# A change to a kernel

A Trainium2 kernel in raw Bass. Each change is traced through the code before it is run; then its result is given, and at the end why.

## The inputs

From the reference program:

~~~python
D_MODEL = 1024
BATCH = 1
SEQ = 1024
DEPTH = 2
DEC_BATCH = 8
DEC_SEQ = 4
PAST_LEN = 4096
PAGE_SIZE = 128
N_MIXERS = 2
N_ATTN_LAYERS = (DEPTH + 1) // 2
N_MLSTM_LAYERS = DEPTH // 2
N_META = 16
EPS = 1e-6
ATT_HEADS = 16
ATT_KV_HEADS = 4
ATT_GROUP = ATT_HEADS // ATT_KV_HEADS
ATT_HEAD_DIM = D_MODEL // ATT_HEADS
WINDOW = 128
ATT_BLOCK = 128
NUM_BUCKETS = 32
MAX_DISTANCE = 128
ML_HEADS = 4
ML_DK = (D_MODEL // 2) // ML_HEADS
ML_DV = D_MODEL // ML_HEADS
ML_CHUNK = 64
GATE_SOFTCAP = 15.0
D_FF = 4 * D_MODEL
kernel_name = "hybrid_swa_sink_mlstm_decoder_step"
~~~

The reference program's inputs, by name, type and shape:

~~~text
x_prompt: float32 [1, 1024, 1024]
x_sample: float32 [8, 4, 1024]
cache_k: float32 [1, 8, 128, 4, 64]
cache_v: float32 [1, 8, 128, 4, 64]
state_C: float32 [1, 8, 4, 128, 256]
state_n: float32 [1, 8, 4, 128]
state_m: float32 [1, 8, 4]
meta_tokens: float32 [16, 1024]
rel_table: float32 [32, 16]
norm_mix: float32 [2, 1024]
norm_mlp: float32 [2, 1024]
attn_w_qkv: float32 [1, 1024, 1536]
attn_q_norm: float32 [1, 64]
attn_k_norm: float32 [1, 64]
attn_sinks: float32 [1, 16]
attn_w_o: float32 [1, 1024, 1024]
mlstm_w_in: float32 [1, 1024, 3072]
mlstm_w_gate: float32 [1, 1024, 8]
mlstm_b_gate: float32 [1, 8]
mlstm_out_norm: float32 [1, 1024]
mlstm_w_out: float32 [1, 1024, 1024]
mlp_w_up: float32 [2, 1024, 4096]
mlp_w_down: float32 [2, 4096, 1024]
~~~

## The kernel

This version passes the check below. Parts that the changes do not touch are left out, as marked.

~~~python
from contextlib import ExitStack
import numpy as np
import concourse.bass as bass
from concourse import mybir
F32 = mybir.dt.float32
F32R = mybir.dt.float32r
ACT = mybir.ActivationFunctionType
ALU = mybir.AluOpType
AX = mybir.AxisListType.X
P = 128
D = 1024
KC = D // P
SEQ, META, NB, NS = 1024, 16, 8, 4
SAMPLE = NB * NS
BLK = 128
NBLK = SEQ // BLK
COL_S = SEQ
COL_M = SEQ + SAMPLE
T = SEQ + SAMPLE + META
TG = 358
TP = 3 * TG
TG1 = COL_M // 3
TILES = NBLK + 1
LAST = SAMPLE + META
EPS = 1e-6
QH, KH, HD, WIN = 16, 4, 64, 128
MH, DK, DV = 4, 128, 256
VH = DV + 1
FF = 4096
SLICES = 8
NEG = -1e30
CAP = 15.0
# ... lines 33 to 35 left out
U_IN = U_MLP0 + 8 * SLICES
# ... lines 37 to 40 left out
N_IN = N_MLP0 + 12 * SLICES
# ... lines 42 to 87 left out
def scan_constant():
    keep = np.ones((MH, TP), np.float32)
# ... lines 90 to 98 left out
CONST_COLS = _n
def build(nc, a, out, scratch):
    with ExitStack() as ctx:
        R0 = 16512
# ... lines 103 to 109 left out
        BUF = 4320
        RC = R4 + 4 * BUF
        def at(name, offset, shape, dt=F32):
            return nc.alloc_sbuf_tensor_at(name, shape, dt, offset=offset)
        x = at("x", R0, [P, KC, TP])
        x_tok = at("x_tok", R1, [P, TILES, D])
        h_hi = at("h_hi", R1, [P, KC, TP], F32R)
        h_lo = at("h_lo", R2, [P, KC, TP], F32R)
# ... lines 118 to 127 left out
        rstd = at("rstd", R4 + 2 * BUF, [P, 3, TG])
# ... lines 129 to 134 left out
        bias = at("bias", R0 + 8608 + 9216, [P, QH, 2 * BLK])
# ... lines 136 to 138 left out
        at_c = RC + (CONST_COLS * 4 + 31) // 32 * 32
        gains = at("gains", at_c, [P, 5, KC])
# ... lines 141 to 147 left out
        gain_of = (0, 2, 1, 3)
        ident = cst[:, slice(*CONST_AT["ident"])]
        ones = cst[:, slice(*CONST_AT["ones"])]
        head_ones = cst[:, slice(*CONST_AT["head_ones"])]
        ps = ctx.enter_context(nc.psum_tensor("ps", [P, 8, 512], F32))
        def grp(ap):
            return ap.rearrange("p (g n) -> p g n", g=3)
        def grp1(ap):
            return ap[:, 0:COL_M].rearrange("p (g n) -> p g n", g=3)
        def rstd1(rows=slice(0, P)):
            return grp1(rstd[rows, :, :].rearrange("p g n -> p (g n)"))
        def sem(name):
            return ctx.enter_context(nc.semaphore(name))
# ... lines 161 to 167 left out
        out_ready = sem("out_ready")
        out_free = sem("out_free")
        norm_sq, norm_acc, norm_summed = sem("norm_sq"), sem("norm_acc"), sem("norm_summed")
        norm_ln, norm_rstd = sem("norm_ln"), sem("norm_rstd")
        norm_hi, norm_lo = sem("norm_hi"), sem("norm_lo")
# ... lines 173 to 209 left out
        def out_banks(n):
            return 3 * (n % 2)
# ... lines 212 to 235 left out
        def pe_unit(pe, u, n, hi, lo, sides=None, first_norm=None, side_at=(2, 4, 6), w=TG):
            pe.wait_ge(w_lo_ready, u + 1)
            if n >= 2:
                pe.wait_ge(out_free, n - 1)
            for k in range(KC):
                if first_norm is not None:
                    pe.wait_ge(norm_lo, KC * first_norm + k + 1)
                if sides and k in side_at:
                    sides(side_at.index(k))
                last = chunk_mms(u % 4, k, 8, slice(0, P), out_banks(n), hi, lo, k, k == 0, k == KC - 1, w)
            last.then_inc(out_ready, 1)
        def norm_cols(m):
            return slice(0, COL_M if m == 3 else TP)
        def norm_act(act, m, f, x, h_hi):
            t = norm_cols(m)
            nc.scalar.activation(h_hi[:, f, t], x[:, f, t], ACT.Copy,
                                 scale=gains[:, gain_of[m], f:f + 1]).then_inc(norm_hi, 1)
# ... lines 253 to 268 left out
        def norm_pe(pe, m, g):
            pe.wait_ge(norm_acc, (KC - 1) * (m + 1))
            if g == 2:
                pe.wait_ge(norm_ln, 3 * m + 1)
            w = TG1 if m == 3 else TG
            nc.tensor.matmul(ps[:, 6 + g % 2, 0:w], ones, acc[:, g * w:g * w + w], start=True, stop=True
                             ).then_inc(norm_summed, 1)
        def norm_rstd_act(act, m):
            r, w = (rstd1(), TG1) if m == 3 else (rstd[:, :, :], TG)
            for g in range(3):
                act.wait_ge(norm_summed, 3 * m + g + 1)
                nc.scalar.activation(r[:, g, :], ps[:, 6 + g % 2, 0:w], ACT.Ln, scale=1.0 / D,
                                     bias=eps[:, 0:1]).then_inc(norm_ln, 1)
            act.wait_ge(norm_ln, 3 * m + 3)
            nc.scalar.activation(r, r, ACT.Exp, scale=-0.5).then_inc(norm_rstd, 1)
        def times_rstd(dst, n, scale=1.0, rows=slice(0, P), w=TG):
# ... lines 285 to 290 left out
        small = []
# ... lines 292 to 322 left out
        def take_x(eng, c, half):
            n = x_rows(c)
            eng.wait_ge(xt_ready, 2 * c + half + 1)
            src = ps[:, (2 * c + half) % 8, :].rearrange("p (f n) -> p f n", f=4)[:, :, 0:n]
            return x[:, 4 * half:4 * half + 4, c * P:c * P + n], src
        def load_qkv(sp, r):
            w = a["attn_w_qkv"][0].rearrange("(k p) n -> p k n", p=P)
            if r >= 2:
                gp, i = (r - 2) // 2, 2 * (r % 2)
                dst = raw_k8[:, r % 2, :, :].rearrange("p k (c g d) -> p k c g d", c=2, g=2)
# ... lines 333 to 355 left out
        def qkv_side_pe(pe, u, g):
# ... lines 357 to 368 left out
            else:
                pe.wait_ge(out_free, u + 1)
                src = vT[u]
# ... lines 372 to 385 left out
        def qkv_side_act(act, u):
            for g in range(3):
# ... lines 388 to 391 left out
                nc.scalar.activation(head_rstd[:, g, :], ps[:, side_bank(3 * u + g), 0:TG], ACT.Ln,
                                     scale=1.0 / HD, bias=eps[:, 0:1]).then_inc(qk_ln, 1)
# ... lines 394 to 414 left out
        def qkv_side_dve(dve, u):
            for g in range(3):
# ... lines 417 to 423 left out
                else:
# ... lines 425 to 428 left out
                    n, tiles = (P, 4) if g < 2 else (LAST, 1)
# ... lines 430 to 456 left out
        def caches_v(sp):
            for i in range(2):
                src = a["cache_k" if i == 0 else "cache_v"][0]
# ... lines 460 to 481 left out
        def line_src(base, dims):
            return bass.AP(scratch["line"].tensor, base, dims)
# ... lines 484 to 525 left out
        def att_scores_pe(pe, n):
# ... lines 527 to 530 left out
            for i in range(2):
                for par in range(2):
                    rows = slice(HD * par, HD * par + HD)
# ... lines 534 to 598 left out
        def att_softmax_dve(dve, n):
# ... lines 600 to 607 left out
            src = ps[0:nq, 2 * (n % 2):2 * (n % 2) + 2, :].rearrange("p b (i s) -> p (b i) s", i=2)
# ... lines 609 to 643 left out
        def att_pT_act(act, n):
# ... lines 645 to 650 left out
            src = ps[:, 4:6, :].rearrange("p b (i c s) -> p (b i) c s", i=2, c=2)
# ... lines 652 to 658 left out
        def o_views(n):
# ... lines 660 to 662 left out
            src = ps[:, 6 + n % 2, 0:2 * BLK].rearrange("p (i s) -> p i s", i=2)[:, :, 0:nq]
            return src, o_hi[:, c:c + 2, qc:qc + nq], o_lo[:, c:c + 2, qc:qc + nq]
        def att_o_dve(dve, n):
            src, hi, lo = o_views(n)
# ... lines 667 to 727 left out
        def spread_dve(dve):
# ... lines 729 to 733 left out
            for gp in range(2):
                for par in range(2):
                    g = 2 * gp + par
                    rows = slice(HD * par, HD * par + HD)
                    dst = q_big[rows, gp, :, 16 * g:16 * g + 16].rearrange("p b (c i) -> p b c i", i=NS)
                    src = q[rows, 4 * gp:4 * gp + 4, COL_S:COL_M].rearrange("p c (b i) -> p b c i", i=NS)
# ... lines 740 to 759 left out
        def sample_bias_pool(pool):
# ... lines 761 to 765 left out
            for b in range(NB):
                pool.wait_ge(sb_built, 2 + b)
                rows = slice(64 * (b % 2), 64 * (b % 2) + 64)
# ... lines 769 to 838 left out
        def sample_o(gp, par):
            rows = slice(HD * par, HD * par + HD)
            src = ps[rows, 6, 256 * gp:256 * gp + 256].rearrange("p (b h c i) -> p b h c i", b=NB, h=2, i=NS)
# ... lines 842 to 844 left out
        def sample_o_act(act):
            act.wait_ge(s_turns, 7)
            for k in range(4):
                src, hi, lo = sample_o(k % 2, k // 2)
                nc.scalar.activation(hi, src, ACT.Copy).then_inc(so_hi, 1)
        def sample_o_dve(dve):
            for k in range(4):
                src, hi, lo = sample_o(k % 2, k // 2)
                dve.wait_ge(so_hi, 2 * (k // 2) + 2)
                nc.vector.tensor_tensor(lo, src, hi.bitcast(F32), ALU.subtract).then_inc(so_lo, 1)
        def add_x_dve(dve, n, f, x, m):
            dve.wait_ge(out_ready, n + 1)
            view, w = (grp1, TG1) if m == 3 else (grp, TG)
            nc.vector.tensor_tensor(view(x[:, f, :]), view(x[:, f, :]), ps[:, out_banks(n):out_banks(n) + 3, 0:w],
                                    ALU.add).then_inc(out_free, 1)
# ... lines 860 to 876 left out
        def wo_pe(pe):
# ... lines 878 to 887 left out
            group_pe(pe, U_WO, N_WO, 2, o_hi, o_lo, TG).then_inc(out_ready, 1)
            group_pe(pe, U_WO + 1, N_WO + 1, 2, o_hi, o_lo, TG).then_inc(out_ready, 1)
            for c in range(2, KC):
                pe_unit(pe, U_WO + c, N_WO + c, o_hi, o_lo)
        def project_act(act, u0, n0, m, x, h_hi):
            for c in range(KC):
                split_hi_static(act, u0 + c + AHEAD)
                act.wait_ge(out_free, n0 + c + 1)
                norm_act(act, m, c, x, h_hi)
        def project_dve(dve, u0, n0, m, x, h_hi, h_lo):
# ... lines 898 to 904 left out
            dve.wait_ge(out_ready, n0 + KC)
            for c in range(KC):
                norm_lo_dve(dve, m, c, x, h_hi, h_lo)
        def mlp_slice_sp(sp, layer, u0, i):
# ... lines 909 to 911 left out
            for j in range(4):
                slot = (r0 + j) % 2
                sp.wait_ge(w_lo_ready, i * 8 + (2 * (r0 + j) - 2))
                if j < 2:
                    src = up[:, :, bass.ds(i * 512 + 256 * j, 256)]
                    sp.dma_start(raw_k8[:, slot, :, :], src).then_inc(raw_in[slot], 16)
                else:
                    src = down[:, bass.ds(i * 4, 4), 512 * (j - 2):512 * (j - 2) + 512]
                    sp.dma_start(raw_k4[:, slot, :, :], src).then_inc(raw_in[slot], 16)
# ... lines 921 to 936 left out
        def mlp_slice_act(act, layer, u0, n0, i, prefetch=8, norm=None):
            ups = 4 * SLICES * layer
            t, _, _ = mlp_cols(layer)
            for j in range(8):
                if j < prefetch:
                    mlp_split_hi(act, u0, n0, i, j)
                if j < 4:
                    act.wait_ge(out_free, i * 12 + (n0 + j + 1))
                    nc.scalar.activation(act_hi[:, j, t], relu[j % 2][:, t], ACT.Square).then_inc(up_done, 1)
                elif norm:
                    for o in (2 * j - 8, 2 * j - 7):
                        act.wait_ge(out_free, i * 12 + (n0 + 5 + o))
# ... lines 949 to 951 left out
        def mlp_slice_dve(dve, layer, u0, n0, i, x, prefetch=8, norm=None):
# ... lines 953 to 955 left out
            for j in range(8):
                if j < prefetch:
                    mlp_split_lo(dve, u0, i, j)
                if j < 4:
                    n = n0 + j
                    dve.wait_ge(out_ready, i * 12 + (n + 1))
                    nc.vector.scalar_tensor_tensor(out=view(relu[j % 2][:, :]),
                                                   in0=ps[:, out_banks(n):out_banks(n) + 3, 0:w], scalar=0.0,
                                                   in1=r, op0=ALU.max, op1=ALU.mult
                                                   ).then_inc(out_free, 1)
                    dve.wait_ge(out_free, i * 12 + (n + 1))
# ... lines 967 to 972 left out
                    nc.vector.tensor_tensor(act_lo[:, j, t], relu_sq[:, t], act_hi[:, j, t].bitcast(F32),
                                            ALU.subtract).then_inc(act_split, 1)
                else:
                    for o in (2 * j - 8, 2 * j - 7):
                        n = n0 + 4 + o
                        dve.wait_ge(out_ready, i * 12 + (n + 1))
                        dve.wait_ge(out_free, i * 12 + (n0 + o - 7))
                        nc.vector.tensor_tensor(view(x[:, o, :]), view(x[:, o, :]),
                                                ps[:, out_banks(n):out_banks(n) + 3, 0:w], ALU.add
                                                ).then_inc(out_free, 1)
# ... lines 983 to 989 left out
        def mlp_slice_pe(pe, layer, u0, n0, i, h_hi, h_lo):
            ups = 4 * SLICES * layer
            _, w, _ = mlp_cols(layer)
            for j in range(8):
# ... lines 994 to 996 left out
                for c in range(1 if j < 4 else 2):
                    o = j if j < 4 else 4 + 2 * (j - 4) + c
                    pe.wait_ge(out_free, i * 12 + (n0 + o - 1))
                    for k in range(deep):
# ... lines 1001 to 1004 left out
                        pass_hi(slot, k, deep, slice(P * c, P * c + P), out_banks(n0 + o), hi, k == 0, w)
                    for k in range(deep):
                        if o == 0:
                            pe.wait_ge(norm_lo, KC * (2 * layer + 1) + k + 1)
                        last = pass_lo(slot, k, deep, slice(P * c, P * c + P), out_banks(n0 + o), lo, k == deep - 1, w)
# ... lines 1010 to 1023 stand in the diff
        qk = at("qk", R3, [P, KC, TP])
        v = at("v", R0, [P, TILES, MH, VH])
        og = at("og", R1, [P, KC, TP])
# ... lines 1027 to 1029 left out
        h_hi2 = at("h_hi2", R0, [P, KC, TP], F32R)
# ... lines 1031 to 1049 left out
        n_cols = at("n_cols", R0 + 34368 + 1536, [P, NB * MH + MH])
        colv = at("colv", at_c + 352, [P, TILES, 2 * MH])
        mlast = at("mlast", at_c + 352 + 288, [P, MH])
        wk0 = at("wk0", at_c + 352 + 320, [P, MH])
        a_sb = at("a_sb", at_c + 352 + 352, [P, 2, MH])
        yst = at("yst", at_c + 352 + 384, [P, 5, MH])
        sc = at("sc", at_c + 352 + 480, [P, 8])
        dec_s = at("dec_s", at_c + 352 + 512, [P, SAMPLE])
        w_s = at("w_s", at_c + 352 + 640, [P, MH, SAMPLE])
# ... lines 1059 to 1080 stand in the diff
         cup_ready, c_new) = (sem(s) for s in (
             "bc_free", "kT_ready", "st_ready", "dm_ready", "decay_ready", "sw_ready", "kts_ready", "qs_ready",
             "num_ready", "dd_step", "sq_ready", "z_ready", "ln_z", "r_ready", "ytok_ready", "yT_ready", "y_ready",
             "yhi_ready", "ylo_ready", "cup_ready", "c_new"))
# ... lines 1085 to 1092 left out
        def gates_pool(pool):
            pool.wait_ge(out_free, N_IN)
            pool.dma_start(scratch["x1"], x[:, :, :]).then_inc(x1_saved, 16)
            pool.wait_ge(x1_saved, 16)
            pool.wait_ge(norm_lo, 3 * KC)
            pool.wait_ge(norm_sq, 3 * KC)
            pool.wait_ge(out_ready, N_IN + 1)
            pool.dma_start(keep[:, :], a["keep"]).then_inc(keep_in, 16)
            pool.dma_start(m0[:, :], a["state_m"][0].rearrange("b h -> h b"),
# ... lines 1102 to 1128 stand in the diff
        def gates_dve(dve):
            dve.wait_ge(out_ready, N_IN + 1)
# ... lines 1131 to 1140 stand in the diff
                step[0] += 1
                ins.then_inc(gate_dve, 1)
                dve.wait_ge(gate_dve, step[0])
            dve.wait_ge(norm_summed, 9)
            do(nc.vector.memset(rows_u[:, :], 0.0))
            do(nc.vector.memset(rows_m[:, :], 0.0))
            dve.wait_ge(x1_saved, 16)
            do(nc.vector.memset(jump[:, :], 0.0))
            do(nc.vector.memset(m_prev[:, COL_M:T], 0.0))
            dve.wait_ge(keep_in, 32)
# ... lines 1151 to 1157 stand in the diff
            do(nc.vector.memset(jump[:, COL_S:COL_M:NS], NEG))
            do(nc.vector.tensor_copy(u_s[:, :], rows_u[0:MH, COL_S:COL_M]))
            do(nc.vector.tensor_tensor(u_s[:, 0:SAMPLE:NS], u_s[:, 0:SAMPLE:NS], m0[:, :], ALU.max))
            do(nc.vector.tensor_tensor_scan(m_rel[:, COL_M:T], jump[:, COL_M:T], rows_u[0:MH, COL_M:T], 0.0,
                                            ALU.add, ALU.max))
            do(nc.vector.tensor_tensor_scan(m_rel[:, 0:SEQ], jump[:, 0:SEQ], rows_u[0:MH, 0:SEQ],
                                            m_rel[:, T - 1:T], ALU.add, ALU.max))
            do(nc.vector.tensor_tensor_scan(m_rel[:, COL_S:COL_M], jump[:, COL_S:COL_M], u_s[:, :], 0.0,
# ... lines 1166 to 1168 left out
            do(nc.vector.tensor_copy(m_prev[:, BLK:SEQ].rearrange("p (c n) -> p c n", n=BLK),
                                     m_abs[:, BLK - 1:SEQ - 1:BLK].unsqueeze(2).to_broadcast([MH, NBLK - 1, BLK])))
            do(nc.vector.tensor_copy(m_prev[:, COL_S:COL_M].rearrange("p (b n) -> p b n", n=NS),
                                     m0[:, :].unsqueeze(2).to_broadcast([MH, NB, NS])))
            do(nc.vector.tensor_tensor(m_prev[:, 0:T], m_prev[:, 0:T], m_rel[:, 0:T], ALU.subtract))
            do(nc.vector.tensor_scalar(rows_m[32:32 + MH, 0:T], m_rel[:, 0:T], -1.0, None, ALU.mult))
            return step[0]
        GATE_STEPS = 21
        def gates_act2(act):
# ... lines 1178 to 1183 stand in the diff
                           allow_slow_non_contiguous=True).then_inc(stored, 16)
            pool.dma_start(out[11][0].rearrange("b h -> h b"), m_abs[:, COL_S + NS - 1:COL_M:NS],
                           allow_slow_non_contiguous=True).then_inc(stored, 16)
        def rows_to_hbm(pool):
            pool.wait_ge(gate_act, 4)
            pool.dma_start(line_src(0, [[TP, MH], [1, T]]), rows_m[32:32 + MH, 0:T]).then_inc(rows_out, 16)
            pool.dma_start(line_src(MH * TP, [[TP, MH], [1, T]]), rows_m[64:64 + MH, 0:T]).then_inc(rows_out, 16)
            pool.dma_start(line_src(2 * MH * TP, [[TP, MH], [1, T]]), rows_u[0:MH, 0:T]).then_inc(rows_out, 16)
            pool.dma_start(line_src(3 * MH * TP, [[TP, MH], [1, T]]), rows_m[96:96 + MH, 0:T]).then_inc(rows_out, 16)
        def mlast_load(sp):
            sp.wait_ge(rows_out, 64)
            sp.wait_ge(out_ready, N_IN + 1)
# ... lines 1196 to 1202 stand in the diff
            sp.dma_start(sc[:, 1:2], line_src(3 * MH * TP + COL_S, cols), allow_slow_non_contiguous=True
                         ).then_inc(s_in, 16)
            sp.dma_start(dec_s[:, :], line_src(COL_S, [[TP, MH], [0, SAMPLE], [1, SAMPLE]])).then_inc(s_in, 16)
            sp.dma_start(w_s[:, :, :], line_src(MH * TP + COL_S, [[0, P], [TP, MH], [1, SAMPLE]])
                         ).then_inc(s_in, 16)
            sp.dma_start(n0_rows[:, :], a["state_n"][0].rearrange("b h k -> (b h) k")).then_inc(s_in, 16)
        def bc_load(pool, c):
            pool.wait_ge(out_ready, N_OUT - 1 if c == 1 else N_OUT)
            if c > 2:
                pool.wait_ge(bc_free, c - 2)
            pool.dma_start(bc[:, (c + 1) % 2, :, :], line_src(BLK * (c - 1), [[0, P], [TP, 2 * MH], [1, BLK]])
# ... lines 1214 to 1242 stand in the diff
                pe.wait_ge(v2_taken, 4 * ((s - 2) // 3) + ((s - 2) % 3 + 1 if (s - 2) % 3 < 2 else 4))
            pe.wait_ge(out_free, N_IN + 1 + 8 + vc + 1)
            for t in range(4 * g, min(4 * g + 4, TILES)):
                n = x_rows(t)
                last = nc.tensor.transpose(ps[0:n, side_bank(s), (t % 4) * P:(t % 4) * P + P],
                                           stage[:, t * P:t * P + n], ident)
            if g == 2:
                h32 = 32 * (vc // 2)
                last = nc.tensor.matmul(ps[h32:h32 + SAMPLE, side_bank(s), P:2 * P], stage[:, COL_S:COL_M], ident,
                                        start=True, stop=True)
            last.then_inc(vt2_ready, 1)
        def s_prep_pe(pe):
            pe.wait_ge(out_free, N_IN + 1 + 8)
# ... lines 1256 to 1268 left out
        def s_decay_act(act):
            act.wait_ge(s_masked, 1)
            nc.scalar.activation(dec_s[:, :], dec_s[:, :], ACT.Exp, bias=sc[:, 0:1]).then_inc(s_decay, 1)
        def s_prep_dve(dve):
# ... lines 1273 to 1275 left out
            nc.vector.tensor_copy(n_s[:, :], ps[:, 7, 256:256 + NB * MH])
            nc.vector.tensor_tensor(sw_s[:, :], ps[:, 7, P:P + SAMPLE], dec_s[:, :], ALU.mult).then_inc(s_prep, 1)
        def in_pe(pe):
            for c in range(24):
# ... lines 1280 to 1290 stand in the diff
                dve.wait_ge(stored, 16 * 2)
                nc.vector.memset(v[SAMPLE:64, NBLK, :, :], 0.0).then_inc(v_ones, 1)
                dve.wait_ge(v_ones, 1)
                nc.vector.memset(v_s[:, DV:VH], 1.0)
                nc.vector.memset(v[:, :, :, DV:VH], 1.0)
            for g in range(3):
                dve.wait_ge(vt2_ready, 3 * vc + g + 1)
                n, tiles = (P, 4) if g < 2 else (LAST, 1)
# ... lines 1299 to 1305 left out
        def in_act(act):
            for c in range(24):
# ... lines 1308 to 1318 left out
                if c >= 16:
                    act.wait_ge(out_free, N_IN + c + 2)
                    nc.scalar.activation(stage[:, 0:COL_M], stage[:, 0:COL_M], ACT.Sigmoid).then_inc(o_sig, 1)
        def in_dve(dve):
# ... lines 1323 to 1329 stand in the diff
                if c == 9:
                    s_prep_dve(dve)
                if 9 <= c < 17:
                    in_side_dve(dve, c - 9)
# ... lines 1334 to 1337 left out
                dve.wait_ge(out_ready, n + 1)
# ... lines 1339 to 1369 left out
        def og_load(sp):
            sp.wait_ge(out_ready, N_OUT)
# ... lines 1372 to 1378 left out
        def hview(bank, n, rows=P):
            return ps[0:rows, bank, 0:MH * n].rearrange("p (h n) -> p h n", h=MH)
        def keys_pe(pe, c):
            if c:
# ... lines 1383 to 1385 left out
                cs, n = slice(BLK * (c - 1), BLK * c), BLK
            else:
                pe.wait_ge(v2_taken, 32)
                cs, n = slice(COL_S, T), LAST
# ... lines 1390 to 1392 left out
        def scores_pe(pe, c):
            cs = slice(BLK * (c - 1), BLK * c)
# ... lines 1395 to 1407 left out
        def outputs_pe(pe, c):
            pe.wait_ge(qs_ready, c)
            if c == 1:
                pe.wait_ge(out_free, N_OUT)
# ... lines 1412 to 1424 left out
        def states_pe(pe, c):
            pe.wait_ge(kts_ready, c + 1)
            rows, t = (slice(SAMPLE, LAST), NBLK) if c == 0 else (slice(0, P), c - 1)
            if c == 0:
                pe.wait_ge(out_free, N_OUT - 1)
# ... lines 1430 to 1452 left out
        def dm_pool(pool, c):
            bc_wait(pool, c)
            if c == 1:
                pool.wait_ge(out_ready, N_OUT - 1)
# ... lines 1457 to 1460 left out
        def qs_pool(pool, c):
            bc_wait(pool, c)
            if c == 1:
                pool.wait_ge(out_ready, N_OUT)
# ... lines 1465 to 1488 left out
        def scores_dve(dve, c):
# ... lines 1490 to 1493 left out
            nc.vector.tensor_tensor(sw[:, :, :], hview(7, P), decay[:, :, :], ALU.mult).then_inc(sw_ready, 1)
        def keys_dve(dve, c):
            dve.wait_ge(kT_ready, c + 1)
            if c:
                dve.wait_ge(cup_ready, 4 * c)
                rows, wk = slice(0, P), decay[:, :, P - 1:P]
            else:
                dve.wait_ge(wk0_ready, 1)
                rows, wk = slice(SAMPLE, LAST), wk0[SAMPLE:LAST, :].unsqueeze(2)
            n = rows.stop - rows.start
            nc.vector.tensor_tensor(kts[rows, :, :], ps[rows, 6, :].rearrange("p (h n) -> p h n", h=MH),
                                    wk.to_broadcast([n, MH, P]), ALU.mult).then_inc(kts_ready, 1)
        def states_dve(dve, c, heads=range(MH)):
            if c:
                dve.wait_ge(bc_free, c)
            for h in heads:
# ... lines 1510 to 1512 left out
                else:
                    dve.wait_ge(c_new, 4 * c - 3 + h)
                    ins = nc.vector.scalar_tensor_tensor(out=cst_[:, h, :], in0=cst_[:, h, :],
                                                         scalar=a_sb[:, c % 2, h:h + 1],
                                                         in1=ps[:, state_bank(c, h), 0:VH],
                                                         op0=ALU.mult, op1=ALU.add)
                ins.then_inc(c_new, 1)
# ... lines 1520 to 1526 stand in the diff
                                    ).then_inc(dd_step, 1)
            dve.wait_ge(dd_step, c)
            nc.vector.scalar_tensor_tensor(out=yst[:, 3, :], in0=yst[:, 1, :], scalar=EPS, in1=yst[:, 2, :],
                                           op0=ALU.mult, op1=ALU.add).then_inc(z_ready, 1)
        OG_FOR = {1: (0, 2), 2: (1,), 5: (3,)}
        def y_gate_dve(dve, c):
# ... lines 1533 to 1537 left out
            nc.vector.tensor_tensor(y_g[:, :, :], ps[:, 2:4, :].rearrange("p b (f n) -> p (b f) n", f=4),
                                    og[:, :, BLK * (c - 1):BLK * c], ALU.mult).then_inc(y_ready, 1)
        def y_lo_dve(dve, c):
            cs = slice(BLK * (c - 1), BLK * c)
# ... lines 1542 to 1544 left out
        def chunks_dve(dve):
# ... lines 1546 to 1548 left out
            for c in range(1, TILES):
# ... lines 1550 to 1557 left out
                if c < NBLK:
                    keys_dve(dve, c + 1)
                else:
                    dve.wait_ge(c_new, 4 * TILES)
                    nc.vector.tensor_copy(n_cols[:, NB * MH:].unsqueeze(2), cst_[:, :, DV:VH])
                    s_root_dve(dve)
                y_gate_dve(dve, c)
# ... lines 1565 to 1571 stand in the diff
                                            bias=colv[SAMPLE:LAST, NBLK, h:h + 1])
            last.then_inc(wk0_ready, 1)
        def decay_act(act, c):
            act.wait_ge(dm_ready, c)
# ... lines 1576 to 1590 left out
        def root_act(act, c):
# ... lines 1592 to 1594 left out
            nc.scalar.activation(yst[:, 4, :], yst[:, 3, :], ACT.Exp, scale=-0.5).then_inc(r_ready, 1)
# ... lines 1596 to 1600 left out
        def y_hi_act(act, c):
            act.wait_ge(y_ready, c)
            nc.scalar.activation(y_hi[:, :, BLK * (c - 1):BLK * c], y_g[:, :, :], ACT.Copy).then_inc(yhi_ready, 1)
# ... lines 1604 to 1628 left out
        def s_num_pe(pe):
            pe.wait_ge(sw_ready, NBLK)
# ... lines 1631 to 1643 left out
        def s_out_act(act):
# ... lines 1645 to 1650 left out
            nc.scalar.activation(sc[:, 6:7], sc[:, 5:6], ACT.Exp, scale=-0.5).then_inc(s_r, 1)
            act.wait_ge(s_r, 1)
            nc.scalar.activation(y_s[:, :], ps[:, 7, 0:DV], ACT.Copy, scale=sc[:, 6:7]).then_inc(s_y, 1)
        def s_root_dve(dve):
# ... lines 1655 to 1658 left out
            nc.vector.scalar_tensor_tensor(out=sc[:, 5:6], in0=sc[:, 4:5], scalar=EPS, in1=sc[:, 3:4],
                                           op0=ALU.mult, op1=ALU.add).then_inc(s_z, 1)
# ... lines 1661 to 1676 left out
        def s_hi_act(act):
            act.wait_ge(s_gated, 1)
            nc.scalar.activation(y_hi[:, :, SC], y_gs[:, :, :], ACT.Copy).then_inc(s_hi, 1)
# ... lines 1680 to 1696 left out
        def update_dve(dve, i):
# ... lines 1698 to 1706 left out
            nc.vector.tensor_copy(n_cols[:, MH * b:MH * b + MH].unsqueeze(2), c0b[:, :, DV:VH]).then_inc(sm_n, 1)
# ... lines 1708 to 1717 left out
        def x2_load(sp):
            sp.wait_ge(ylo_ready, NBLK)
# ... lines 1720 to 1722 left out
        def n_pe(pe):
            pe.wait_ge(sm_n, NB)
            nc.tensor.transpose(ps[0:NB * MH + MH, 6, 0:P], n_cols[:, :], ident).then_inc(n_t, 1)
# ... lines 1726 to 1735 left out
        def out_pe(pe):
# ... lines 1737 to 1741 left out
            pe.wait_ge(y_ready, NBLK)
            first_out_pe(pe, 0)
            pe.wait_ge(ylo_ready, NBLK)
            pe.wait_ge(s_lo, 1)
            first_out_pe(pe, 2).then_inc(out_ready, 1)
            for c in range(1, KC):
                sides, at_k = None, (2, 4, 6)
                if c < 5:
                    sides = lambda g, c=c: update_pe(pe, 2 * (c - 1) + g // 2, g % 2)
                    at_k = (1, 3, 5, 7)
                if c == 6:
                    sides = lambda g: n_pe(pe) if g == 0 else None
                pe_unit(pe, U_OUT + c, N_OUT + c, y_hi, y_lo, sides, side_at=at_k, w=TG1)
        def out_dve(dve):
# ... lines 1756 to 1768 left out
            dve.wait_ge(out_ready, N_OUT + KC)
# ... lines 1770 to 1772 left out
        def out_act(act):
            for c in range(KC + 1):
                if c < KC:
                    split_hi_static(act, U_OUT + c + AHEAD)
                for f in NORM3_AT[c]:
                    act.wait_ge(out_free, N_OUT + f + 1)
# ... lines 1779 to 1787 left out
        def y_pe(pe):
            pe.wait_ge(out_free, N_MLP1 + 12 * SLICES)
# ... lines 1790 to 1819 left out
        def _(sp):
# ... lines 1821 to 1839 left out
                mlp_slice_sp(sp, 0, U_MLP0, i)
            for r in range(U_IN // 2, U_MLP1 // 2):
                sp.wait_ge(w_lo_ready, 2 * r - 2)
                if r < U_OUT // 2:
# ... lines 1844 to 1849 stand in the diff
                if r == U_OUT // 2 + 1:
                    og_load(sp)
                    c0_load(sp)
                    x2_load(sp)
# ... lines 1854 to 1866 left out
        def _(pool):
            nc.gpsimd.memset(rel_ext[BUCKETS:BUCKETS + 1, :], 1.0).then_inc(rel_one, 1)
            bias_pool(pool)
            for n in range(NG):
                att_scale_pool(pool, n)
# ... lines 1872 to 1877 stand in the diff
            chunks_pool(pool)
            kb_pool(pool)
            n_store(pool)
            pool.wait_ge(stored, 16 * 2)
        @block.scalar
        def _(act):
# ... lines 1884 to 1888 left out
            for dst, src in small:
                act.dma_start(dst, src, allow_slow_non_contiguous=True).then_inc(const_in, 16)
            for c in range(TILES):
                o, i = take_x(act, c, 0)
                nc.scalar.activation(o, i, ACT.Copy).then_inc(x_by_act, 1)
# ... lines 1894 to 1896 left out
            for f in range(KC):
                norm_act(act, 0, f, x, h_hi)
# ... lines 1899 to 1901 left out
            att_act(act)
            sample_exp_act(act)
            sample_copy_act(act)
# ... lines 1905 to 1914 stand in the diff
            norm_rstd_act(act, 2)
            in_act(act)
            act.preload_act_table_set("natural_log_exp_and_others")
# ... lines 1918 to 1924 left out
            for i in range(0, 2 * TILES, 2):
                o, src = y_take(act, i)
                nc.scalar.activation(o, src, ACT.Copy).then_inc(y_act, 1)
        @block.vector
        def _(dve):
# ... lines 1930 to 1948 left out
            dve.wait_ge(const_in, 16 * len(small))
            nc.vector.tensor_scalar(nsinks[:, :], sinks[:, :], -1.0, None, ALU.mult)
            nc.vector.tensor_scalar(s_sink[:, 1:2], s_sink[:, 0:1], -1.0, None, ALU.mult)
            nc.vector.tensor_scalar(qk_gain[:, 0:1], qk_gain[:, 0:1], HD ** -0.5, None, ALU.mult)
            nc.vector.tensor_scalar(bg15[:, :], bgate[:, :], 1.0 / CAP, None, ALU.mult)
            qkv_dve(dve)
            att_dve(dve)
# ... lines 1956 to 1968 stand in the diff
            mlp_slice_dve(dve, 0, U_MLP0, N_MLP0, SLICES - 1, x, norm=(2, x, h_hi, h_lo))
            gates_dve(dve)
            in_dve(dve)
# ... lines 1972 to 1978 left out
            for i in range(1, 2 * TILES, 2):
                o, src = y_take(dve, i)
                nc.vector.tensor_copy(o, src).then_inc(y_dve, 1)
        @block.tensor
        def _(pe):
# ... lines 1984 to 2038 left out
~~~

## The check

Each version is built for the chip and then run in the instruction-level simulator with its race detector on. The run must end, and the outputs must be finite and agree with the reference within bounds. A version can fail by a data race, a semaphore race, a deadlock, NaN or inf, wrong values, a read of memory that it has not written, or a refusal by the build. The simulator fills memory that was never written with NaN and refuses most reads of bytes that still belong to an earlier tile.

## Change 1, to the kernel above

~~~diff
--- before.py
+++ after.py
@@ -1010,14 +1010,13 @@
                     last.then_inc(out_ready, 1)
         ROWB = 4320
         at_g = at_s + 320 + 64
-        t_i, t_f, b_row, jump, m_rel, m_abs, m_prev, keep = (
+        _, t_f, b_row, jump, m_rel, m_abs, m_prev, keep = (
             at(nm, R0 + i * ROWB, [MH, TP]) for i, nm in enumerate(
                 ["t_i", "t_f", "b_row", "jump", "m_rel", "m_abs", "m_prev", "keep"]))
         u_s = at("u_s", R0 + 8 * ROWB, [MH, SAMPLE])
         m0 = at("m0", R0 + 8 * ROWB + 128, [MH, NB])
         wg_raw = at("wg_raw", at_g + 96, [P, KC, 2 * MH])
-        wg_hi = at("wg_hi", R0 + 34368, [P, KC, 64 + MH], F32R)
-        wg_lo = at("wg_lo", at_c + 352, [P, KC, 64 + MH], F32R)
+        t_if = at("t_if", R0, [2 * MH, TP])
         rows_u = at("rows_u", R4, [P, TP])
         rows_m = at("rows_m", R4 + BUF, [P, TP])
         stage = at("stage", R4 + 3 * BUF, [P, TP])
@@ -1059,22 +1058,21 @@
         v_s = at("v_s", at_c + 352 + 1152, [P, VH])
         k_s = at("k_s", at_c + 352 + 2208, [P, P])
         n_s = at("n_s", at_c + 160, [P, NB * MH])
-        bgate = at("bgate", at_g, [MH, 2])
-        bg15 = at("bg15", at_g + 32, [MH, 2])
+        bgate = at("bgate", at_g, [2 * MH, 1])
+        bg15 = at("bg15", at_g + 32, [2 * MH, 1])
         causal = cst[:, slice(*CONST_AT["causal"])]
         own_causal = cst[:, slice(*CONST_AT["own_causal"])]
-        small += [(bgate[:, :], a["mlstm_b_gate"][0].rearrange("(g h) -> h g", g=2)),
+        small += [(bgate[:, :], a["mlstm_b_gate"].rearrange("l g -> g l")),
                   (wg_raw[:, :, :], a["mlstm_w_gate"][0].rearrange("(k p) n -> p k n", p=P))]
-        wg_cols = [(slice(0, MH), slice(0, MH)), (slice(64, 64 + MH), slice(MH, 2 * MH))]
-        wg_zero, wg_split_hi, wg_split = sem("wg_zero"), sem("wg_split_hi"), sem("wg_split")
+        wg_gained, f_moved = sem("wg_gained"), sem("f_moved")
         keep_in, gate_dve, gate_act = sem("keep_in"), sem("gate_dve"), sem("gate_act")
         vt2_ready, v2_taken, og_done, og_out = (sem(s) for s in
             ("vt2_ready", "v2_taken", "og_done", "og_out"))
         og_in = [sem(f"og_in{i}") for i in range(5)]
         o_sig = sem("o_sig")
         v_ones = sem("v_ones")
-        cols_mm, cols_ready, rows_out, mlast_in, wk0_ready = (sem(s) for s in (
-            "cols_mm", "cols_ready", "rows_out", "mlast_in", "wk0_ready"))
+        cols_in, cols_ready, rows_out, mlast_in, wk0_ready = (sem(s) for s in (
+            "cols_in", "cols_ready", "rows_out", "mlast_in", "wk0_ready"))
         bc_in = [sem("bc_in0"), sem("bc_in1")]
         (bc_free, kT_ready, st_ready, dm_ready, decay_ready, sw_ready, kts_ready, qs_ready, num_ready, dd_step,
          sq_ready, z_ready, ln_z, r_ready, ytok_ready, yT_ready, y_ready, yhi_ready, ylo_ready,
@@ -1102,27 +1100,22 @@
                            allow_slow_non_contiguous=True).then_inc(keep_in, 16)
         def gates_pe(pe):
             n = N_IN
-            pe.wait_ge(wg_split, 1)
-            pe.wait_ge(out_free, n - 1)
+            pe.wait_ge(wg_gained, 1)
             for k in range(KC):
-                pe.wait_ge(norm_lo, 2 * KC + k + 1)
-                if k in (4, 5, 6):
-                    norm_pe(pe, 2, k - 4)
+                pe.wait_ge(out_free, n if k == KC - 1 else n - 1)
                 for g in range(3):
-                    o = ps[0:64 + MH, out_banks(n) + g, 0:TG]
-                    c = slice(g * TG, g * TG + TG)
-                    nc.tensor.matmul(o, wg_hi[:, k, :], h_hi[:, k, c], start=k == 0, stop=False)
-                    nc.tensor.matmul(o, wg_hi[:, k, :], h_lo[:, k, c], start=False, stop=False)
-                    last = nc.tensor.matmul(o, wg_lo[:, k, :], h_hi[:, k, c], start=False, stop=k == KC - 1)
+                    last = nc.tensor.matmul(ps[32 * g:32 * g + 2 * MH, out_banks(n), 0:TG], wg_raw[:, k, :],
+                                            x[:, k, g * TG:g * TG + TG], start=k == 0, stop=k == KC - 1)
             last.then_inc(out_ready, 1)
+            for g in range(3):
+                norm_pe(pe, 2, g)
         def gates_act1(act):
             act.wait_ge(gate_dve, 1)
             act.wait_ge(out_free, N_IN + 1)
-            for i, t in enumerate((t_i, t_f)):
-                last = nc.scalar.activation(t[:, :], t[:, :], ACT.Tanh, scale=1.0 / CAP, bias=bg15[:, i:i + 1])
-            last.then_inc(gate_act, 1)
+            nc.scalar.activation(t_if[:, :], t_if[:, :], ACT.Tanh, scale=1.0 / CAP, bias=bg15[:, 0:1]
+                                 ).then_inc(gate_act, 1)
             act.preload_act_table_set("natural_log_exp_and_others")
-            act.wait_ge(gate_act, 1)
+            act.wait_ge(f_moved, 16)
             nc.scalar.activation(t_f[:, :], t_f[:, :], ACT.Exp, scale=-CAP).then_inc(gate_act, 1)
             act.wait_ge(gate_act, 2)
             nc.scalar.activation(t_f[:, :], t_f[:, :], ACT.Ln, bias=1.0).then_inc(gate_act, 1)
@@ -1131,10 +1124,13 @@
             dve.wait_ge(norm_rstd, 3)
             dve.wait_ge(x1_saved, 16)
             dve.wait_ge(norm_sq, 3 * KC)
-            nc.vector.tensor_tensor(grp(t_i[:, :]), ps[0:MH, out_banks(N_IN):out_banks(N_IN) + 3, 0:TG],
-                                    rstd[0:MH, :, :], ALU.mult).then_inc(gate_dve, 1)
-            nc.vector.tensor_tensor(grp(t_f[:, :]), ps[64:64 + MH, out_banks(N_IN):out_banks(N_IN) + 3, 0:TG],
-                                    rstd[64:64 + MH, :, :], ALU.mult).then_inc(out_free, 1)
+            for g in range(3):
+                rows = slice(32 * g, 32 * g + 2 * MH)
+                last = nc.vector.tensor_tensor(t_if[:, g * TG:g * TG + TG], ps[rows, out_banks(N_IN), 0:TG],
+                                               rstd[rows, g, :], ALU.mult)
+                if g == 0:
+                    last.then_inc(gate_dve, 1)
+            last.then_inc(out_free, 1)
         def gates_dve2(dve):
             step = [1]
             def do(ins):
@@ -1151,7 +1147,7 @@
             dve.wait_ge(gate_act, 3)
             do(nc.vector.tensor_tensor_scan(b_row[:, 0:T], keep[:, 0:T], t_f[:, 0:T], 0.0, ALU.mult, ALU.subtract))
             u = rows_u[0:MH, 0:T]
-            do(nc.vector.scalar_tensor_tensor(out=u, in0=t_i[:, 0:T], scalar=CAP, in1=b_row[:, 0:T],
+            do(nc.vector.scalar_tensor_tensor(out=u, in0=t_if[0:MH, 0:T], scalar=CAP, in1=b_row[:, 0:T],
                                               op0=ALU.mult, op1=ALU.subtract))
             do(nc.vector.tensor_copy(jump[:, BLK:SEQ:BLK], b_row[:, BLK - 1:SEQ - 1:BLK]))
             do(nc.vector.tensor_copy(jump[:, 0:1], b_row[:, T - 1:T]))
@@ -1178,6 +1174,9 @@
             act.wait_ge(gate_dve, GATE_STEPS)
             nc.scalar.activation(rows_m[64:64 + MH, 0:T], m_prev[:, 0:T], ACT.Exp)
             nc.scalar.activation(rows_m[96:96 + MH, 0:T], m_abs[:, 0:T], ACT.Exp, scale=-1.0).then_inc(gate_act, 1)
+        def f_rows_pool(pool):
+            pool.wait_ge(gate_act, 1)
+            pool.dma_start(t_f[:, :], t_if[MH:2 * MH, :]).then_inc(f_moved, 16)
         def gates_out(pool):
             pool.wait_ge(gate_dve, GATE_STEPS)
             pool.dma_start(out[8][0].rearrange("b h -> h b"), m_abs[:, SEQ - 1:SEQ],
@@ -1196,7 +1195,8 @@
             sp.dma_start(mlast[SAMPLE:LAST, :].unsqueeze(2), line_src(T - 1, [[0, META], [TP, MH], [1, 1]]),
                          allow_slow_non_contiguous=True).then_inc(mlast_in, 16)
         def s_loads(sp):
-            sp.wait_ge(cols_mm, 1)
+            sp.wait_ge(rows_out, 64)
+            sp.wait_ge(out_ready, N_IN + 1)
             cols = [[TP, MH], [1, SAMPLE], [1, 1]]
             sp.dma_start(sc[:, 0:1], line_src(2 * MH * TP + COL_S, cols), allow_slow_non_contiguous=True
                          ).then_inc(s_in, 16)
@@ -1214,29 +1214,19 @@
                          ).then_inc(bc_in[(c + 1) % 2], 16)
         def bc_wait(eng, c):
             eng.wait_ge(bc_in[(c + 1) % 2], 16 * ((c + 1) // 2))
-        def cols_pe(pe):
-            pe.wait_ge(gate_act, 4)
-            for t in range(TILES):
+        def cols_load(sp, tiles):
+            sp.wait_ge(rows_out, 64)
+            sp.wait_ge(out_ready, N_IN + 1)
+            for t in tiles:
                 n = x_rows(t)
-                cs = slice(t * P, t * P + n)
-                o = ps[0:n, 6, 2 * MH * t:2 * MH * t + 2 * MH]
-                nc.tensor.matmul(o[:, 0:MH], rows_u[0:64, cs], ident[0:64, 0:MH], start=True, stop=True)
-                last = nc.tensor.matmul(o[:, MH:2 * MH], rows_m[:, cs], ident[:, 96:96 + MH], start=True, stop=True)
-            last.then_inc(cols_mm, 1)
+                sp.dma_start(colv[0:n, t, :].unsqueeze(2), line_src(2 * MH * TP + t * P, [[1, n], [TP, 2 * MH], [1, 1]]),
+                             allow_slow_non_contiguous=True).then_inc(cols_in, 16)
         def cols_dve(dve):
-            dve.wait_ge(cols_mm, 1)
-            for n, t0, t1 in ((P, 0, NBLK), (LAST, NBLK, TILES)):
-                last = nc.vector.tensor_copy(
-                    colv[0:n, t0:t1, :],
-                    ps[0:n, 6, 2 * MH * t0:2 * MH * t1].rearrange("p (t k) -> p t k", k=2 * MH))
-            last.then_inc(cols_ready, 1)
-            dve.wait_ge(cols_ready, 1)
+            dve.wait_ge(cols_in, 16 * TILES)
             floor2 = colv[:, 0:NBLK, MH:2 * MH]
             nc.vector.tensor_tensor(floor2, floor2, floor2, ALU.mult).then_inc(cols_ready, 1)
         def in_side_pe(pe, vc, g):
             s = 3 * vc + g
-            if s == 0:
-                pe.wait_ge(cols_ready, 1)
             if s == 1:
                 pe.wait_ge(s_prep, 1)
             if s >= 2:
@@ -1280,11 +1270,10 @@
                 sides = (lambda g, c=c: in_side_pe(pe, c - 9, g)) if 9 <= c < 17 else None
                 if c == 23:
                     sides = lambda g: first_keys_pe(pe, g)
-                if c == 5:
-                    cols_pe(pe)
                 if c == 8:
                     sides = lambda g: s_prep_pe(pe) if g == 2 else None
-                pe_unit(pe, U_IN + c, N_IN + 1 + c, h_hi, h_lo, sides, w=TG if c < 16 else TG1)
+                pe_unit(pe, U_IN + c, N_IN + 1 + c, h_hi, h_lo, sides, first_norm=2 if c == 0 else None,
+                        w=TG if c < 16 else TG1)
         def in_side_dve(dve, vc):
             if vc == 0:
                 dve.wait_ge(gate_act, 4)
@@ -1323,7 +1312,7 @@
             for c in range(24):
                 n = N_IN + 1 + c
                 split_lo_static(dve, U_IN + c + AHEAD)
-                if c == 6:
+                if c == 20:
                     cols_dve(dve)
                 if c == 7:
                     s_mask_dve(dve)
@@ -1520,7 +1509,7 @@
         def root_dve(dve, c):
             dve.wait_ge(sq_ready, c)
             if c == 1:
-                dve.wait_ge(cols_ready, 2)
+                dve.wait_ge(cols_ready, 1)
             else:
                 dve.wait_ge(ytok_ready, c - 1)
             nc.vector.tensor_tensor(yst[:, 1, :], yst[:, 0, :], colv[:, c - 1, MH:2 * MH], ALU.max
@@ -1565,7 +1554,7 @@
                 y_lo_dve(dve, c)
             s_gate_dve(dve)
         def wk0_act(act):
-            act.wait_ge(cols_ready, 1)
+            act.wait_ge(cols_in, 16 * TILES)
             act.wait_ge(mlast_in, 16)
             for h in range(MH):
                 last = nc.scalar.activation(wk0[SAMPLE:LAST, h:h + 1], mlast[SAMPLE:LAST, h:h + 1], ACT.Exp,
@@ -1844,6 +1833,8 @@
                     load_cols(sp, a["mlstm_w_in"][0], r, 256 * (r - U_IN // 2))
                 else:
                     load_cols(sp, a["mlstm_w_out"][0], r, 256 * (r - U_OUT // 2))
+                if 5 <= r - U_IN // 2 < 8:
+                    cols_load(sp, range(3 * (r - U_IN // 2 - 5), 3 * (r - U_IN // 2 - 5) + 3))
                 if r == U_IN // 2 + 4:
                     mlast_load(sp)
                     s_loads(sp)
@@ -1872,6 +1863,7 @@
                 if n == BUILD_AT:
                     sample_bias_pool(pool)
             gates_pool(pool)
+            f_rows_pool(pool)
             gates_out(pool)
             rows_to_hbm(pool)
             og_pool(pool)
@@ -1905,10 +1897,6 @@
             sample_o_act(act)
             project_act(act, U_WO, N_WO, 1, x, h_hi)
             norm_rstd_act(act, 1)
-            act.wait_ge(wg_zero, 1)
-            for dst, src in wg_cols:
-                last = nc.scalar.activation(wg_hi[:, :, dst], wg_raw[:, :, src], ACT.Copy)
-            last.then_inc(wg_split_hi, 1)
             with act.Fori(0, SLICES - 1) as i:
                 mlp_slice_act(act, 0, U_MLP0, N_MLP0, i)
             mlp_slice_act(act, 0, U_MLP0, N_MLP0, SLICES - 1, norm=(2, x, h_hi))
@@ -1956,13 +1944,9 @@
             sample_copy_dve(dve)
             sample_o_dve(dve)
             project_dve(dve, U_WO, N_WO, 1, x, h_hi, h_lo)
-            nc.vector.memset(wg_hi[:, :, :].bitcast(F32), 0.0)
-            nc.vector.memset(wg_lo[:, :, :].bitcast(F32), 0.0).then_inc(wg_zero, 1)
-            dve.wait_ge(wg_split_hi, 1)
-            for dst, src in wg_cols:
-                last = nc.vector.tensor_tensor(wg_lo[:, :, dst], wg_raw[:, :, src], wg_hi[:, :, dst].bitcast(F32),
-                                               ALU.subtract)
-            last.then_inc(wg_split, 1)
+            nc.vector.tensor_tensor(wg_raw[:, :, :], wg_raw[:, :, :],
+                                    gains[:, gain_of[2], :].unsqueeze(2).to_broadcast([P, KC, 2 * MH]), ALU.mult
+                                    ).then_inc(wg_gained, 1)
             dve.wait_ge(norm_rstd, 2)
             with dve.Fori(0, SLICES - 1) as i:
                 mlp_slice_dve(dve, 0, U_MLP0, N_MLP0, i, x)
~~~

### Trace

1. Hunks in order.
- `t_i` loses its name; `t_if` [8, TP] is placed at R0; `wg_hi`, `wg_lo` go.
- `bgate`, `bg15` become [8, 1]; new semaphores `wg_gained`, `f_moved`, `cols_in`; `cols_mm` and three `wg_*` go.
- `gates_pe`: fp32 matmuls of `wg_raw` with `x` into one bank, partitions 32g..32g+7; `norm_pe(pe, 2, g)` moves behind them.
- `gates_act1`: one Tanh on `t_if`; Exp waits on `f_moved`.
- `gates_dve`: three multiplies into `t_if`.
- `gates_dve2` reads `t_if[0:MH]`.
- `f_rows_pool`: DMA of `t_if[4:8]` to `t_f`.
- `s_loads` waits on `rows_out`, `out_ready`.
- `cols_pe` becomes the DMA `cols_load`; `cols_dve` only squares; `in_side_pe` loses `cols_ready`.
- `in_pe`: first unit gets `first_norm=2`.
- `cols_dve` moves to c = 20; the wait of `root_dve` is renumbered, and `wk0_act` now waits on `cols_in`.
- SP calls `cols_load` at three r; Pool calls `f_rows_pool`.
- The hi/lo split is replaced by an in-place multiply of `wg_raw` by `gains`.

2. Is `x` final when `gates_pe` reads it? In the last slice i = 7, chunk f of `x` is the add with `o = 4 + f`, after which `out_free` = N_MLP0 + 84 + 5 + f. With N_IN = N_MLP0 + 96, chunk 6 gives N_IN − 1 and chunk 7 gives N_IN. The line `pe.wait_ge(out_free, n if k == KC - 1 else n - 1)` covers k = 0..6 with N_IN − 1 and k = 7 with N_IN. The same count frees bank `out_banks(N_IN)`, last read by the add of unit N_IN − 2.

3. Do three interleaved groups in one bank clear each other? Group g writes partitions 0–7, 32–39, 64–71, each its own quadrant. The Trainium skill, "PSUM — Partial Sum Buffer", states that `first_mm` clears bits per bank and written quadrant, and that groups in different quadrants are independent. All three use K = 128 rows from partition 0, so they are column tiles, not row tiles. Both operands are F32, N = 358 ≤ 512, starts 0/32/64 are legal tile positions; the passing `norm_pe` already sends fp32 operands.

4. Values. Old: (wg)ᵀ(x·gain)·rstd. New: (wg·gain)ᵀx·rstd, with `gains[:, gain_of[2], k]` per partition and chunk, matching `(k p) n -> p k n`. The old `(g h) -> h g` bias took input gates from entries 0–3 and forget gates from entries 4–7, each to partitions 0–3; `l g -> g l` (l = 1) now puts them on partitions 0–3 and 4–7, like the rows of `t_if`. `gains` and `wg_raw` are read on DVE after `dve.wait_ge(const_in, 16 * len(small))` for the `small` list; the load of `gains` is left out, its earlier use by `norm_act` sits long before.

5. Overwriting `x` at R0. `t_if` spans 4296 bytes from R0 on partitions 0–7, that is `x[:, 0]`. `gates_dve` first waits `out_ready` N_IN + 1 (matmuls done), `norm_rstd` 3, `x1_saved` 16, `norm_sq` 24; its own `norm_lo` read of `x[:, 0]` comes on DVE before `norm_acc` 21, which `norm_rstd` 3 follows, as with `t_i`. Partitions 4–7 of that range belong to no other gate row: `t_f` starts at R0 + 4320. `norm_act` reads of `x` precede `norm_rstd` 3 on ACT. The operands `ps[rows]` and `rstd[rows]` start together at 32g, only one is SBUF, and the output starts at 0 on 8 partitions; `rstd` holds the same value on all partitions through the `ones` matmul. A partition shift of this kind from 64 to 0 was in the old `t_f` line.

6. Semaphores of the gates. `gate_dve` gets 1 from g = 0, `out_free` gets N_IN + 1 from g = 2; g = 1 carries nothing and sits between them on the Vector queue, which is strict FIFO. `gates_act1` waits for both, then Tanh gives `gate_act` 1. The Pool DMA waits for 1 and writes `t_f` over `x[:, 1]`, partitions 0–3, ordered through Tanh behind the waits of step 5. Exp waits `f_moved` 16 and gives 2, Ln 3, `gates_act2` 4, as before. `gates_pool` ahead of it needs only `norm_lo` 24, `norm_sq` 24, `out_ready` N_IN + 1, none behind `f_moved`.

7. Cycle on PE? `norm_pe(pe, 2, 0)` needs `norm_acc` 21, produced in the last slice and already needed before the old increment. `norm_rstd_act(act, 2)` follows the slice on ACT; g = 2 waits `norm_ln` 7. DVE waits `norm_rstd` 3 only after its slice. Unit c = 0 waits `out_free` N_IN and `norm_lo` 17..24 by `first_norm=2`, which restores the removed `norm_lo` waits. Do SP and `gates_pool` rely on `out_ready` N_IN + 1 implying `norm_summed`? `gates_dve2` keeps its own `norm_summed` 9 before the memsets at R4. `colv`, `mlast`, `sc` lie on the old `wg_lo` bytes, now unused.

8. `s_loads`. The old `cols_mm` implied `gate_act` 4; `mlast_load` just before already waits `rows_out` 64, four DMAs after `gate_act` 4. Nothing weakens here.

9. `cols_load`. r − U_IN//2 = 5, 6, 7 gives tiles 0–2, 3–5, 6–8: nine DMAs, `cols_in` 144 = 16·TILES, and both waiters ask the full 144. Source rows 8..15 of the line are `rows_u[0:4]` then `rows_m[96:100]`, the columns the old identity matmuls picked. Tile 8: offset 1024, n = 48, ends at T = 1072, all written. Highest address 15·TP + 1071 lies inside the `3 * MH * TP` store. Descriptors: 128·8 four-byte runs, 64 per engine. The form matches `mlast_load`.

10. Timing of `cols_in`. SP reaches r + 7 after `w_lo_ready` ≥ U_IN + 12, from `split_lo_static` at c = 11 − AHEAD, well before c = 20; the body of `load_cols` is left out. `wk0_act` feeds `keys_dve(0)` near c = 23. `root_dve` waits `cols_ready` 1, now the square alone. Other readers of `colv` such as `decay_act` are left out; ACT has passed `cols_in` 144 in `wk0_act` if that comes first, which the old `cols_ready` wait there also required.

11. Removed waits on banks 6 and 7. `cols_pe` used bank 6 and `in_side_pe` s = 0 waited for its evacuation; that reader is gone. The earlier reader of bank 6 is the Ln of `norm_rstd_act`, g = 2. Unit c = 2 waits `out_free` N_IN + 2, raised on DVE after `dve.wait_ge(norm_rstd, 3)`, so all later PE writes follow it. `cols_pe` also gave PE `gate_act` 4; `s_prep_pe` reads data of `s_loads`, whose own wait is left out, and `in_side_dve` keeps its `gate_act` 4. `pe.wait_ge(out_free, N_IN + 1 + 8 + vc + 1)` still guards `stage`.

12. Weighing. Counts, banks, bytes and values agree at every printed place, and no fault is certain. The riskiest new access is the Pool DMA into `t_f` over `x[:, 1]` and its read of `t_if`, closed by `pool.wait_ge(gate_act, 1)` and `act.wait_ge(f_moved, 16)`. Next come the unsignalled g = 1 multiply, resting on Vector order, and orders once carried by `cols_mm` through omitted lines. The forecast is a pass, with a race as the likeliest alternative.

Verdict before the run: it passes the check (chance of passing: 66 in 100).

### Result

The version passed the check. It also gave the right result on a Trainium2 chip.

## Why change 1 passed

A near version read memory that it had not written, or went out of bounds:

~~~text
RuntimeError: Attempt to read data for sbuf tensor t_i_109 (id: 66) accessed memory that's potentially conflicting with
  - t_if_120 (line 113, 
~~~

From that version to this one:

~~~diff
--- before.py
+++ after.py
@@ -1011,5 +1011,5 @@
         ROWB = 4320
         at_g = at_s + 320 + 64
-        t_i, t_f, b_row, jump, m_rel, m_abs, m_prev, keep = (
+        _, t_f, b_row, jump, m_rel, m_abs, m_prev, keep = (
             at(nm, R0 + i * ROWB, [MH, TP]) for i, nm in enumerate(
                 ["t_i", "t_f", "b_row", "jump", "m_rel", "m_abs", "m_prev", "keep"]))
@@ -1148,5 +1148,5 @@
             do(nc.vector.tensor_tensor_scan(b_row[:, 0:T], keep[:, 0:T], t_f[:, 0:T], 0.0, ALU.mult, ALU.subtract))
             u = rows_u[0:MH, 0:T]
-            do(nc.vector.scalar_tensor_tensor(out=u, in0=t_i[:, 0:T], scalar=CAP, in1=b_row[:, 0:T],
+            do(nc.vector.scalar_tensor_tensor(out=u, in0=t_if[0:MH, 0:T], scalar=CAP, in1=b_row[:, 0:T],
                                               op0=ALU.mult, op1=ALU.subtract))
             do(nc.vector.tensor_copy(jump[:, BLK:SEQ:BLK], b_row[:, BLK - 1:SEQ - 1:BLK]))
~~~

The change first puts the input and forget gate rows into one tensor: `t_if = at("t_if", R0, [2 * MH, TP])`, placed on the bytes that the tuple still allocates under the name "t_i" (index 0, offset R0). After the change every gate write to the bytes of `t_i` goes through `t_if`: the three multiplies in `gates_dve` and the Tanh in `gates_act1`. Nothing writes through `t_i` any more.

The weak point is the reader in `gates_dve2`. The passing version reads `in0=t_if[0:MH, 0:T]`, the name that wrote the bytes, after `dve.wait_ge(gate_act, 3)`, which follows the Tanh (1), the Exp (2) and the Ln (3).

The near version kept `in0=t_i[:, 0:T]`. The message names the pair: a read of `t_i_109` conflicting with `t_if_120`. The rule comes from the message and the stated check: the simulator refuses most reads through one tensor of bytes that belong to another. Renaming the tuple entry to `_` only removes the stale name; the second hunk is the cure.

Both tensors start at R0 with rows of TP elements, so `t_i[:, 0:T]` addresses the same bytes as `t_if[0:MH, 0:T]`, under the same waits. The near version would likely give right values on a chip (not run). The passing version's chip result is a separate run.

The trace in hindsight. The forecast was right. Steps 5 and 6 carried it: writes into `t_if` and `t_f` ordered, `gate_act` 1 to 4 recounted. The read of `t_if[0:MH]` appears in step 1 alone, and step 12 ranked the Pool DMA riskiest, missing the name under which R0 is read.

Step 10's "from `split_lo_static` at c = 11 − AHEAD" holds: that call handles unit U_IN + c + AHEAD, and `w_lo_ready` ≥ U_IN + 12 needs unit U_IN + 11. Step 6 is wrong in "needs only": `gates_pool` also waits `out_free` N_IN and `x1_saved` 16, though neither lies behind `f_moved`, so its conclusion stands. In step 2, `o = 4 + f` is the `o` of `mlp_slice_pe`; in the add of `mlp_slice_dve` `o` is f, and the counts are the same.

Steps 4, 10 and 11 rested on left-out lines. The simulator pass settles, for the checker, the unsignalled g = 1 multiply and the orders once carried by `cols_mm`.

To carry over. When a new tensor is placed on the offset of an old one and the writers move to the new name, list every reader of the old name and confirm that each now reads through the tensor that writes those bytes.
